# A change to a kernel

A Trainium2 kernel in Tile for eight cores. Each change is traced through the code before it is run; then its result is given, and at the end why.

## The inputs

From the reference program:

~~~python
D_MODEL = 1024
BATCH = 1
SEQ = 512
DEPTH = 2
N_BRANCH = 4
HEAD_DIM = 64
BRANCH_WIDTH = D_MODEL // N_BRANCH
N_HEADS = BRANCH_WIDTH // HEAD_DIM
NORM_EPS = 1e-6
RW_DECAY_LORA = 64
RW_AAA_LORA = 64
RW_GATE_LORA = 128
RW_DECAY_SCALE = 0.606531
RW_LN_EPS = 64e-5
SB_BLOCK = 128
RET_CHUNK = 128
RET_GN_EPS = 1e-5
ROPE_BASE = 10000.0
CONV_WIDTH = 31
CONV_LN_EPS = 1e-5
D_FF = 2816
N_EXPERTS = 8
TOP_K = 2
D_FF_EXPERT = 1408
MOE_BLOCK = 256
RW_IN = 3 * BRANCH_WIDTH + RW_DECAY_LORA + RW_AAA_LORA + RW_GATE_LORA
SB_IN = 3 * BRANCH_WIDTH
RET_IN = 4 * BRANCH_WIDTH
CONV_IN = 2 * BRANCH_WIDTH
N_IN = RW_IN + SB_IN + RET_IN + CONV_IN
MIX_SPLITS = [RW_IN, RW_IN + SB_IN, RW_IN + SB_IN + RET_IN]
RW_SPLITS = [BRANCH_WIDTH, 2 * BRANCH_WIDTH, 3 * BRANCH_WIDTH,
             3 * BRANCH_WIDTH + RW_DECAY_LORA, 3 * BRANCH_WIDTH + RW_DECAY_LORA + RW_AAA_LORA]
kernel_name = "hybrid_rwkv7_stickbreak_retnet_conformer_moe"
~~~

The reference program's inputs, by name, type and shape, before any split over the cores:

~~~text
x: bfloat16 [1, 512, 1024]
norm_mix: bfloat16 [2, 1024]
w_in: bfloat16 [2, 1024, 3328]
rw_mu: bfloat16 [2, 1024]
rw_w0: bfloat16 [2, 256]
rw_w2: bfloat16 [2, 64, 256]
rw_a0: bfloat16 [2, 256]
rw_a2: bfloat16 [2, 64, 256]
rw_g2: bfloat16 [2, 128, 256]
rw_k_k: bfloat16 [2, 256]
rw_k_a: bfloat16 [2, 256]
rw_r_k: bfloat16 [2, 4, 64]
rw_ln_w: bfloat16 [2, 256]
rw_ln_b: bfloat16 [2, 256]
sb_q_norm: bfloat16 [2, 64]
sb_k_norm: bfloat16 [2, 64]
ret_gn: bfloat16 [2, 256]
conv_dw: bfloat16 [2, 31, 256]
conv_b: bfloat16 [2, 256]
conv_ln_w: bfloat16 [2, 256]
conv_ln_b: bfloat16 [2, 256]
w_gate: bfloat16 [2, 4, 1024, 1024]
w_branch: bfloat16 [2, 4, 256, 1024]
w_out: bfloat16 [2, 1024, 1024]
norm_ffn: bfloat16 [2, 1024]
ffn_w1: bfloat16 [1, 1024, 2816]
ffn_w3: bfloat16 [1, 1024, 2816]
ffn_w2: bfloat16 [1, 2816, 1024]
router: bfloat16 [1, 1024, 8]
moe_w1: bfloat16 [1, 8, 1024, 1408]
moe_w3: bfloat16 [1, 8, 1024, 1408]
moe_w2: bfloat16 [1, 8, 1408, 1024]
~~~

## The kernel

This version passes the check below. Parts that the changes do not touch are left out, as marked.

~~~python
import numpy as np
import ml_dtypes
from concourse import mybir
import concourse.bass as bass
BF = mybir.dt.bfloat16
F32 = mybir.dt.float32
AF = mybir.ActivationFunctionType
OP = mybir.AluOpType
ALL = ("core_a", "core_b", "hbm")
GROUPS = [list(range(8))]
S = 512
D = 1024
# ... lines 13 to 24 left out
def _consts():
# ... lines 26 to 53 left out
    for r in range(8):
# ... lines 55 to 61 left out
        kk = np.arange(S)
# ... lines 63 to 74 left out
    ol = np.zeros((8, 128, 8), np.float32)
    for r in range(8):
        ol[r, :, :r] = 1
    c["onel"] = ol
# ... lines 79 to 94 stand in the diff
        def ps(shape=(128, 512), dt=F32, tag="po"):
            return PS.tile(list(shape), dt, name="bank_" + tag, tag=tag)
        def pr(shape=(128, 512), dt=F32):
            return ps(shape, dt, "pr")
        loads = {}
        def load(pool, name, shape, dt, src, eng=None, tag=None):
            t_ = pool.tile(list(shape), dt, name=name, tag=tag or name, bufs=2 if tag == "wi" else 1)
            loads[name] = (eng or nc.sync).dma_start(out=t_[:], in_=src)
            return t_
        def cload(name, dt, per_core=False):
            src = cd[name]
# ... lines 106 to 114 left out
        identb = cload("ident", BF)
        pcol = {}
        for nm in ("norm_mix", "norm_ffn"):
            t_ = CP.tile([128, 2, 8], BF, name="pb_" + nm)
            for l in range(2):
                (nc.sync if nm == "norm_mix" and l == 0 else nc.gpsimd).dma_start(
                    out=t_[:, l], in_=ins[nm][l].rearrange("(j p) -> p j", p=128))
            f_ = CP.tile([128, 2, 8], F32, name="pf_" + nm)
# ... lines 123 to 139 stand in the diff
            wi = WP.tile([128, 8, 1152], BF, name="wi", tag="wi", bufs=2)
            cols = [(0, 0, 64), (64, 256, 64), (128, 512, 64), (192, 1280, 64), (576, 2048, 64), (704, 1792, 64),
                    (832, 1024, 64), (896, 2560, 64), (960, 1536, 64), (1024, 2304, 64)]
            for dst, so, n in cols[:3]:
                nc.sync.dma_start(out=wi[:, :, dst:dst + n], in_=src[:, :, bass.ds(h64 + so, n)])
            nc.sync.dma_start(out=wi[:, :, 256:512], in_=src[:, :, 768:1024])
# ... lines 146 to 152 left out
            wc = WP.tile([128, 8, 2, 4, 32], BF, name="wc")
# ... lines 154 to 156 left out
        def load_params():
            def col(name, src, n, L=2, off=0, dyn=None, dst=None):
                t_ = CP.tile([128, L], BF, name="pb_" + name)
                a = src if dyn is None else src[:, bass.ds(dyn + off, n)]
                nc.gpsimd.dma_start(out=t_[0:n, :], in_=a.rearrange("l c -> c l"))
                f_ = CP.tile([128, L], F32, name="pf_" + name)
                V.tensor_copy(f_[0:n, :], t_[0:n, :])
                pcol[name] = f_
            mu = ins["rw_mu"]
            t_ = CP.tile([128, 4, 2], BF, name="pb_mu")
# ... lines 167 to 173 left out
            V.tensor_copy(muf[:], t_[:])
            omu = CP.tile([128, 4, 2], F32, name="omu")
            V.tensor_scalar(omu[:], muf[:], -1.0, 1.0, op0=OP.mult, op1=OP.add)
            pcol["mu"], pcol["omu"] = muf, omu
            for nm in ("rw_w0", "rw_a0", "rw_k_k", "rw_k_a", "rw_ln_w", "rw_ln_b", "ret_gn"):
                col(nm, ins[nm], 64, dyn=h64g)
# ... lines 180 to 186 stand in the diff
            V.tensor_scalar(ka[:], pcol["rw_k_a"][0:64], -0.5, 1.0, op0=OP.mult, op1=OP.add)
# ... lines 188 to 198 stand in the diff
            for l in range(2):
                for s in range(4):
                    st = (30 - s) % 4
                    n = 8 if s < 3 else 7
                    src = ins["conv_dw"][l][st:31:4, bass.ds(pidg * 32, 32)]
                    nc.gpsimd.dma_start(out=dwb[32 * s:32 * s + 32, l, 8 - n:8], in_=src.rearrange("m c -> c m"))
# ... lines 205 to 207 left out
        wi, wc = load_win(0)
# ... lines 209 to 228 left out
        sel4 = CP.tile([128, 32], F32, name="sel4")
        V.tensor_copy(sel4[:], identb[:, 0:32])
        for s in range(1, 4):
            V.tensor_tensor(sel4[:], sel4[:], identb[:, 32 * s:32 * s + 32], op=OP.add)
        def load_merge(l):
            wg = WP.tile([128, 4, 8, 128], BF, name="wg")
# ... lines 235 to 245 stand in the diff
        mergew = load_merge(0)
        oneh = cload("oneh", F32, True)
        onel = cload("onel", F32, True)
# ... lines 249 to 258 left out
        def allgather(dst, src):
            with tc.collective(replica_groups=GROUPS, shared_outs=[dst[:]], sems=1) as cc:
                (rv,) = cc.sems
                inc = cc.remote_dma_broadcast_einops(dst[:], src[:], remote_sem=rv, repeat="R p f -> S p R f")
                cc.wait_inc(rv, inc, acquire=[dst[:]])
        def alltoall(dst, src):
            with tc.collective(replica_groups=GROUPS, shared_outs=[dst[:]], sems=1) as cc:
# ... lines 266 to 274 stand in the diff
        hT = hTp[:, :, 2:S + 2]
        zero1 = CP.tile([128, 1], F32, name="zero1")
        V.memset(zero1[:], 0.0)
        def first_norm():
            ss = P.tile([128, 4], F32, name="ss0")
            rs = P.tile([128, 4], F32, name="rs0")
# ... lines 281 to 288 stand in the diff
            for j in range(8):
                p_ = ps((128, 512), BF)
                for b in range(4):
                    T.transpose(p_[:, 128 * b:128 * b + 128], xs[:, b, 128 * j:128 * j + 128], identb[:])
                if j % 2:
                    A.activation(hT[:, j], p_[:], AF.Copy, scale=pcol["norm_mix"][:, 0, j:j + 1])
                else:
                    V.tensor_scalar(hT[:, j], p_[:], pcol["norm_mix"][:, 0, j:j + 1], None, op0=OP.mult)
            p_ = ps((128, 512), BF)
            xo = P.tile([128, 4, 128], BF, name="xo", tag="send")
            V.tensor_copy(xo[:], xt[:, :, bass.ds(pidv * 128, 128)])
# ... lines 300 to 330 stand in the diff
            pc = lambda n, p=64: pcol[n][0:p, l:l + 1]
            f4 = lambda a: a.rearrange("p c t -> p (c t)")
# ... lines 333 to 351 stand in the diff
                for j in range(8):
                    T.matmul(p_[0:m], lhsT=wi[:, j, c0:c0 + m], rhs=hT[:, j], start=(j == 0), stop=(j == 7))
                return p_
# ... lines 355 to 361 stand in the diff
                A.activation(e[0:n], p_[0:n, 2:258], AF.Copy, scale=pcol["omu"][0:n, idx, l:l + 1])
                V.scalar_tensor_tensor(o[0:n], p_[0:n, 1:257], pcol["mu"][0:n, idx, l:l + 1], e[0:n], op0=OP.mult, op1=OP.add)
                return o
            rk = shifted(projh(0), 128, 0, t256("rk", p=128))
            wa = shifted(projh(256), 128, 2, t256("wa", p=128))
            pqg = projq(832)
            psk = proj(192, 64)
            gg = shifted(projh(384), 128, 3, t256("gg", p=128))
            vv = shifted(projh(128, 64), 64, 1, P.tile([64, 256], BF, name="vv"))
            r_ = rk[0:64]
            k_ = t256("k_")
# ... lines 373 to 397 stand in the diff
                V.tensor_copy(tw2[:], wa[64:128])
                pz = pr()
                T.matmul(pz[0:64, 0:256], lhsT=w2t[0:64], rhs=tw[0:64], start=True, stop=True)
                T.matmul(pz[0:64, 256:512], lhsT=a2t[0:64], rhs=tw2[:], start=True, stop=True)
                lw = t256("lw")
                A.activation(lw[:], pz[0:64, 0:256], AF.Tanh, scale=0.5, bias=pc("rw_w0"))
                ta = t256("ta")
                A.activation(ta[:], pz[0:64, 256:512], AF.Tanh, scale=0.5, bias=pc("rw_a0"))
# ... lines 406 to 413 stand in the diff
                A.activation(Pi[:], L_[:], AF.Exp, scale=-1.0)
                Pp = t256("Pp")
                V.tensor_tensor(Pp[:], L_[:], lw[:], op=OP.subtract)
                A.activation(Pp[:], Pp[:], AF.Exp)
                km = t256("km")
                V.tensor_scalar(km[:], ta[:], pc("rw_k_a"), pc("omka"), op0=OP.mult, op1=OP.add)
# ... lines 420 to 434 left out
                mtx = P.tile([128, 4096], BF, name="mtx", tag="big2")
                MT = mtx[:, 0:1024].rearrange("p (c q t) -> p c q t", c=2, q=4)
                xm = mtx[:, 1024:2048].rearrange("p (q c t) -> p q c t", q=4, c=2)
                tok = mtx[:, 2048:2560].rearrange("p (c q t) -> p c q t", c=2, q=4)
# ... lines 439 to 442 left out
                for q in range(1):
                    V.tensor_tensor(xm[:, q], pX[:], invm[:, q].unsqueeze(1).to_broadcast([128, 2, 128]), op=OP.mult)
                for c in range(2):
                    cs = slice(128 * c, 128 * c + 128)
                    p_ = pr()
                    arc = ar[:, c].rearrange("p a t -> p (a t)")
# ... lines 449 to 454 stand in the diff
                X, Xt = xm[:, 0], xt16
                Ti, Tti = b2("Ti0"), b2("Tti0")
                V.tensor_tensor(f4(Ti[:]), f4(X), id4[:], op=OP.add)
                V.tensor_tensor(f4(Tti[:]), f4(Xt[:]), id4[:], op=OP.add)
                ptA = pr((128, 2, 4, 64), BF)
# ... lines 460 to 468 left out
                for q in range(3):
# ... lines 470 to 475 left out
                    if q < 2:
                        A.activation(Xn[:], pn[:], AF.Copy)
                        A.activation(Xtn[:], pnt[:], AF.Copy)
                        X, Xt = Xn, Xtn
# ... lines 480 to 510 left out
                gh = b2("gh")
# ... lines 512 to 531 left out
                allgather(sg, se)
                pe = pr((128, 2, 128))
                for c in range(2):
# ... lines 535 to 547 stand in the diff
                gate = t256("gate", BF)
                A.activation(gate[:], pbg[0:64, 256:512], AF.Copy)
                s0 = P.tile([64, 64], BF, name="s0")
                V.tensor_scalar(s0[:], sg[:, bass.ds((pidv // 2) * 2, 1), :].rearrange("p o k -> p (o k)"), flag[:], None, op0=OP.mult)
                psC = pr((128, 64))
# ... lines 553 to 569 stand in the diff
                om = mix[:, 0:1536].bitcast(F32)
                at = mix[:, 1536:2304]
                for q, (o, n, co) in enumerate(((0, 256, 0), (256, 512, 257))):
                    p_ = ps()
                    T.matmul(p_[:, 0:n], lhsT=qs[:, 128 * q:128 * q + 128], rhs=ks[:, 0:n], start=True, stop=False)
                    T.matmul(p_[:, 0:n], lhsT=identb[:], rhs=sbneg[:, o:o + n], start=False, stop=True)
# ... lines 576 to 580 left out
                rq2 = t256("rq2", p=128)
                V.tensor_tensor(rq2[:], prq[:, 0:256], rotq[:], op=OP.mult)
                rq = t256("rq", BF)
                V.tensor_tensor(rq[:], rq2[0:64], rq2[64:128], op=OP.add)
                prk = proj(576)
                rk2 = ring("sf", "rk2", [128, S])
# ... lines 587 to 614 stand in the diff
                        T.matmul(pvt[:, b], lhsT=hT[:, j, 128 * b:128 * b + 128], rhs=wi[:, j, 960:1088], start=(j == 0), stop=(j == 7))
                vt = mix[:, 3072:3584].rearrange("p (b c) -> p b c", b=4)
                A.activation(vt, pvt[:], AF.Copy)
                ptt = ps((128, 6, 128), BF)
                for j in range(6):
                    T.transpose(ptt[:, j], at[:, 128 * j:128 * j + 128], identb[:])
# ... lines 621 to 627 left out
                qoff = [0, 0, 128, 128]
                coff = [0, 256, 512, 640]
                qn = [256, 256, 128, 128]
                rs_ = mix[:, 2304:3072]
                for js, o, n in (((0, 1), 0, 512), ((2, 3), 512, 256)):
                    p_ = ps()
# ... lines 634 to 702 stand in the diff
            for i in range(4):
                p_ = ps()
                pv_ = p_[:].rearrange("p (k b i) -> p b k i", k=4, b=2)
                for h in range(4):
                    if i == 0:
                        T.matmul(p_[:].rearrange("p (b t) -> p b t", b=2), lhsT=wb[0:64, 0, h],
                                 rhs=rb[0:64, 2 * h:2 * h + 2, 0:256], start=(h == 0), stop=(h == 3))
                    elif i < 3:
                        base, c0 = ((64, 0), (0, 256))[i - 1]
# ... lines 712 to 722 left out
            G.tensor_tensor(mg[2][:], mg[2][:], mg[3][:], op=OP.add)
            mb = ring("b1", "mb", [128, S], BF)
            V.tensor_tensor(mb[:], mg[0][:], mg[2][:], op=OP.add)
            rm = P.tile([128, 8, S], BF, name="rm", tag="big0")
            allgather(rm, mb)
            p_ = ps()
# ... lines 729 to 739 stand in the diff
            hid = P.tile([128, nt, S], BF, name="hid", tag="hid")
            for f in range(nt):
                m = min(128, nf - 128 * f)
                p1, p3 = ps(), ps()
                for j in range(8):
                    T.matmul(p1[0:m], lhsT=w1[:, j, 128 * f:128 * f + m], rhs=hT[:, j], start=(j == 0), stop=(j == 7))
                for j in range(8):
                    T.matmul(p3[0:m], lhsT=w3[:, j, 128 * f:128 * f + m], rhs=hT[:, j], start=(j == 0), stop=(j == 7))
                th = ring("sf", "fth", [128, S])
# ... lines 749 to 761 left out
            rx = P.tile([128, 8, S], BF, name="rx", tag="big2")
            alltoall(rx, sx)
            p_ = ps()
            for r in range(8):
                T.matmul(p_[:], lhsT=identb[:], rhs=rx[:, r], start=(r == 0), stop=(r == 7))
            V.scalar_tensor_tensor(xown[:], p_[:], 0.5, xown[:], op0=OP.mult, op1=OP.add)
# ... lines 768 to 775 stand in the diff
                    T.matmul(pl[:, b], lhsT=xg[:, j, 128 * b:128 * b + 128], rhs=rt2[:, j], start=(j == 0), stop=(j == 7))
            for b in range(4):
# ... lines 778 to 785 stand in the diff
            lgl, lg, mx, le, ge = t48("lgl"), t48("lg"), t48("mx"), t48("le"), t48("ge")
            V.tensor_copy(lgl[:], pl[:, :, 8:16])
            V.tensor_tensor(lg[:], pl[:, :, 0:8], lgl[:], op=OP.add)
            V.tensor_tensor(le[:], lg[:], oneh[:].unsqueeze(1).to_broadcast([128, 4, 8]), op=OP.mult)
            lo = t4("lo")
# ... lines 791 to 801 left out
            for b in range(1, 4):
                T.matmul(pp[:, b:4], lhsT=onesb[:], rhs=selb[:, 0:4 - b], start=False, stop=(b == 3))
            for b in range(4):
                T.matmul(pp[:, 4:5], lhsT=onesb[:], rhs=selb[:, b:b + 1], start=(b == 0), stop=(b == 3))
            pos = t4("pos")
            V.scalar_tensor_tensor(pos[:], pp[:, 0:4], 1.0, sel[:], op0=OP.add, op1=OP.mult)
# ... lines 808 to 816 stand in the diff
            V.scalar_tensor_tensor(gt_[:], lo[:], 2.0, mx[:, :, 0], op0=OP.mult, op1=OP.subtract)
            V.tensor_tensor(gt_[:], gt_[:], mx[:, :, 1], op=OP.subtract)
            V.tensor_tensor(gt_[:], gt_[:], rs[:], op=OP.mult)
            A.activation(gt_[:], gt_[:], AF.Tanh, scale=0.5)
            V.tensor_scalar(gt_[:], gt_[:], 0.25, 0.25, op0=OP.mult, op1=OP.add)
            sx = P.tile([128, 8, S], BF, name="sx", tag="big0")
            gain = pcol["norm_ffn"]
            def experts(s0, n, first):
# ... lines 825 to 850 left out
                for t0, m in ms:
# ... lines 852 to 854 left out
                    g_ = ring("b1", "pgt", [128, S], BF)
                    V.tensor_copy(g_[0:m], p_[0:m])
                    pgt.append(g_)
                for f in range(nt):
# ... lines 859 to 862 left out
                    th = ring("sf", "mth", [128, n])
# ... lines 864 to 887 left out
            for s0 in range(CAP, S, CAP):
                with tc.If(rc > s0):
                    experts(s0, min(CAP, S - s0), False)
            rx = P.tile([128, 8, S], BF, name="rx", tag="big2")
            alltoall(rx, sx)
            p_ = ps()
            for r in range(8):
# ... lines 895 to 904 stand in the diff
        norm_from(send_x(), pcol["norm_ffn"][:, 0])
        ffn(fw1, fw3, fw2, 352)
        xg = send_x()
        mw1 = load(WP, "mw1", [128, 8, 1408], BF, ins["moe_w1"][0, 0].rearrange("(j p) c -> p j c", p=128))
        mw3 = load(WP, "mw3", [128, 8, 1408], BF, ins["moe_w3"][0, 0].rearrange("(j p) c -> p j c", p=128))
# ... lines 910 to 912 left out
        V.tensor_tensor(rtf[:], rt[:], pcol["norm_ffn"][:, 1].unsqueeze(2).to_broadcast([128, 8, 8]), op=OP.mult)
        V.tensor_copy(rt2[:, :, 0:8], rtf[:])
        V.tensor_tensor(rt2[:, :, 8:16], rtf[:], rt2[:, :, 0:8], op=OP.subtract)
        lastn = norm_from(xg, pcol["norm_mix"][:, 1])
        tc.add_manual_dep(loads["mw1"].ins, lastn.ins.name, mybir.DependencyInfo(mybir.DependencyClass.Sync, mybir.DependencyReason.DATA), reason="after the exchange")
# ... lines 918 to 924 stand in the diff
            for j in range(8):
                T.transpose(p_[:, 128 * j:128 * j + 128], xf[:, j, 128 * b:128 * b + 128], identb[:])
            if b % 2:
                A.activation(ot[:, b], p_[:], AF.Copy)
# ... lines 929 to 931 left out
~~~

## The check

Each version is built for the chip and then run in the instruction-level simulator with its race detector on. The run must end, and the outputs must be finite and agree with the reference within bounds. A version can fail by a data race, a semaphore race, a deadlock, NaN or inf, wrong values, a read of memory that it has not written, or a refusal by the build. The simulator fills memory that was never written with NaN and refuses most reads of bytes that still belong to an earlier tile. Tile gives a tile its slot at its first write; tiles of one tag take their slots in the order in which the code first writes them, while other ready work may be reordered; a deadlock over slots is found when the kernel is built. The race detector takes semaphore waits and drains, with what follows from them, as order. Queue order serves between TensorE's matmuls and transposes, except in the row-tile case below; on another engine it does not order a compute instruction's write after an earlier compute instruction's read, whatever the distance. It also counts as data races, when nothing orders them, two engines on one PSUM bank and 32-partition quadrant, reads included; two matmuls from different row tiles of one tiling mode into one bank and quadrant; and two Pool instructions in which different Q7 cores both read or both write the same 16 partitions, the cores being counted from each operand's start partition. A wait on an engine's compute instruction covers its earlier compute instructions. Most reads of SBUF or PSUM bytes last written under another tensor's name are refused, padding included.

## Change 1, to the kernel above

~~~diff
--- before.py
+++ after.py
@@ -79,16 +79,17 @@
     c["ltri"] = lt.astype(bf)
     c["iota"] = np.tile(np.arange(192, dtype=np.float32), (128, 1)).astype(bf)
     return c
-def kernel(tc, ins, outs, dbg=None):
+def kernel(tc, ins, outs):
     nc = tc.nc
     V, A, G, T = nc.vector, nc.scalar, nc.gpsimd, nc.tensor
     pid = nc.sync.partition_id()
     pidv = nc.vector.partition_id()
     h64 = (pid // 2) * 64
-    b64 = (pidv % 2) * 64
     pidg = nc.gpsimd.partition_id()
     h64g = (pidg // 2) * 64
-    b256 = (pidv % 2) * 256
+    pidt = nc.tensor.partition_id()
+    o64 = (pidt % 2) * 64
+    o256 = (pidt % 2) * 256
     cd = {k: nc.inline_tensor(v, name="cst_" + k) for k, v in _consts().items()}
     with tc.sbuf_pool(name="cst", bufs=1) as CP, tc.sbuf_pool(name="wt", bufs=1) as WP, \
             tc.sbuf_pool(name="act", bufs=1) as P, tc.psum_pool(name="ps", bufs=4) as PS:
@@ -123,17 +124,12 @@
             for l in range(2):
                 V.tensor_copy(f_[:, l], t_[:, l])
             pcol[nm] = f_
-        onesf = CP.tile([128, 128], F32, name="onesf")
+        onesf = CP.tile([128, 1], F32, name="onesf")
         V.memset(onesf[:], 1.0)
-        nhalf = CP.tile([128, 4], F32, name="nhalf")
+        nhalf = CP.tile([128, 8], F32, name="nhalf")
         V.memset(nhalf[:], -0.5)
         onesb = CP.tile([128, 128], BF, name="onesb")
         V.memset(onesb[:], 1.0)
-        epsc = {}
-        for nm, v in (("n6", 1e-6), ("rw", 64e-5), ("n5", 1e-5), ("one", 1.0), ("l12", 0.5 * float(np.log(1e12)))):
-            e = CP.tile([128, 1], F32, name="eps_" + nm)
-            V.memset(e[:], v)
-            epsc[nm] = e
         w_in = ins["w_in"]
         def load_win(l):
             src = w_in[l].rearrange("(j p) c -> p j c", p=128)
@@ -180,7 +176,9 @@
             col("rw_r_k", ins["rw_r_k"].rearrange("l h c -> l (h c)"), 64, dyn=h64g)
             col("sb_q_norm", ins["sb_q_norm"], 64)
             col("sb_k_norm", ins["sb_k_norm"], 64)
-            col("conv_b", ins["conv_b"], 32, dyn=pidg * 32)
+            cvb = CP.tile([1, 2, 32], BF, name="cvb")
+            nc.gpsimd.dma_start(out=cvb[:], in_=ins["conv_b"][:, bass.ds(pidg * 32, 32)].unsqueeze(0))
+            pcol["conv_b"] = cvb
             for nm in ("rw_w0", "rw_a0"):
                 V.tensor_scalar(pcol[nm][0:64], pcol[nm][0:64], 0.5, None, op0=OP.mult)
             ka = CP.tile([64, 2], F32, name="omka")
@@ -188,11 +186,11 @@
             V.tensor_scalar(pcol["rw_k_a"][0:64], pcol["rw_k_a"][0:64], 0.5, None, op0=OP.mult)
             pcol["omka"] = ka
             for nm in ("conv_ln_w", "conv_ln_b"):
-                t_ = CP.tile([32, 2, 8], BF, name="pb_" + nm)
+                t_ = CP.tile([64, 2, 4], BF, name="pb_" + nm)
                 for l in range(2):
-                    nc.gpsimd.dma_start(out=t_[:, l], in_=ins[nm][l].rearrange("(j p) -> p j", p=32))
-                f_ = CP.tile([32, 2, 8], F32, name="pf_" + nm)
-                V.tensor_copy(f_[:], t_[:])
+                    nc.gpsimd.dma_start(out=t_[:, l], in_=ins[nm][l].rearrange("(j p) -> p j", p=64))
+                f_ = CP.tile([64, 2, 4], F32, name="pf_" + nm)
+                V.tensor_scalar(f_[:], t_[:], 0.5, None, op0=OP.mult)
                 pcol[nm] = f_
             dwb = CP.tile([128, 2, 8], BF, name="dwb")
             V.memset(dwb[:], 0.0)
@@ -235,11 +233,8 @@
             for i in range(4):
                 nc.sync.dma_start(out=wg[:, i], in_=ins["w_gate"][l, i].rearrange("(j p) c -> p j c", p=128))
             wb = WP.tile([128, 4, 4, 128], BF, name="wb")
-            for i, base in ((0, 0), (1, 64), (2, 0)):
+            for i, base in ((0, 0), (1, 64), (2, 0), (3, 64)):
                 nc.sync.dma_start(out=wb[base:base + 64, i], in_=ins["w_branch"][l, i].rearrange("(h p) c -> p h c", p=64))
-            for g in range(2):
-                nc.sync.dma_start(out=wb[64 + 32 * g:96 + 32 * g, 3],
-                                  in_=ins["w_branch"][l, 3, 128 * g:128 * g + 128, :].rearrange("(j p) c -> p j c", p=32))
             wo = WP.tile([128, 8, 128], BF, name="wo")
             nc.sync.dma_start(out=wo[:], in_=ins["w_out"][l].rearrange("(j p) c -> p j c", p=128))
             return wg, wb, wo
@@ -266,9 +261,19 @@
                 (rv,) = cc.sems
                 inc = cc.remote_dma_broadcast_einops(dst[:], src[:], remote_sem=rv, rearrange="R p S f -> S p R f")
                 cc.wait_inc(rv, inc, acquire=[dst[:]])
-        def rsqrt_ps(out, pst, scale, eps_ap, tmp):
-            A.activation(tmp, pst, AF.Ln, scale=scale, bias=eps_ap)
-            A.activation(out, tmp, AF.Exp, scale=-0.5)
+        def rsqrt_cols(src, n, nm):
+            r = P.tile([128, n], F32, name=nm)
+            hi = P.tile([128, n], BF, name=nm + "h")
+            lo = P.tile([128, n], BF, name=nm + "l")
+            G.tensor_tensor(r[:], src, nhalf[:, 0:n], op=OP.pow)
+            V.tensor_copy(hi[:], r[:])
+            V.tensor_tensor(lo[:], r[:], hi[:], op=OP.subtract)
+            return hi, lo
+        def bcast(out, parts, i0, n, m):
+            for i in range(n):
+                for k, r in enumerate(parts):
+                    T.matmul(out[:, 128 * i:128 * i + 128], lhsT=r[:, i0 + i:i0 + i + 1].to_broadcast([128, m]), rhs=identb[:],
+                             start=(k == 0), stop=(k == len(parts) - 1))
         xown = P.tile([128, S], F32, name="xown")
         hTp = P.tile([128, 8, S + 2], BF, name="hTp")
         V.memset(hTp[:, :, 0:2], 0.0)
@@ -281,8 +286,8 @@
             junk = P.tile([128, D], BF, name="junk", tag="big1")
             for b in range(4):
                 A.activation(junk[:], xt[:, b], AF.Square, accum_out=ss[:, b:b + 1])
-            A.activation(rs[:], ss[:], AF.Ln, scale=1.0 / D, bias=epsc["n6"][:])
-            A.activation(rs[:], rs[:], AF.Exp, scale=-0.5)
+            V.tensor_scalar(rs[:], ss[:], 1.0 / D, 1e-6, op0=OP.mult, op1=OP.add)
+            G.tensor_tensor(rs[:], rs[:], nhalf[:, 0:4], op=OP.pow)
             xs = P.tile([128, 4, D], BF, name="xs", tag="big2")
             for b in range(4):
                 V.tensor_scalar(xs[:, b], xt[:, b], rs[:, b:b + 1], None, op0=OP.mult)
@@ -300,31 +305,32 @@
             for b in range(4):
                 T.transpose(p_[:, 128 * b:128 * b + 128], xo[:, b], identb[:])
             V.tensor_copy(xown[:], p_[:])
+        def row_rs(xg, nm):
+            ss = P.tile([128, 4], F32, name=nm + "s")
+            V.reduce_sum(ss[:], xg[:, :, S:S + 8].bitcast(F32).rearrange("p r b -> p b r"), axis=mybir.AxisListType.X)
+            V.tensor_scalar(ss[:], ss[:], 1.0 / D, 1e-6, op0=OP.mult, op1=OP.add)
+            rs = P.tile([128, 4], F32, name=nm)
+            G.tensor_tensor(rs[:], ss[:], nhalf[:, 0:4], op=OP.pow)
+            return rs
         def norm_from(xg, gain):
-            sq = P.tile([128, 8, S], BF, name="sq", tag="big1")
+            rs = row_rs(xg, "nrs")
+            rsb = P.tile([128, 4], BF, name="nrsb")
+            V.tensor_copy(rsb[:], rs[:])
             xs = P.tile([128, 8, S], BF, name="xg2", tag="big2")
-            pss = ps()
             for j in range(8):
-                if j % 2:
-                    V.tensor_tensor(sq[:, j], xg[:, j], xg[:, j], op=OP.mult)
-                else:
-                    A.activation(sq[:, j], xg[:, j], AF.Square)
-                T.matmul(pss[:], lhsT=onesb[:], rhs=sq[:, j], start=(j == 0), stop=(j == 7))
-                V.tensor_scalar(xs[:, j], xg[:, j], gain[:, j:j + 1], None, op0=OP.mult)
-            lnt = ring("sf", "lnt", [128, S])
-            table_b()
+                V.tensor_scalar(xs[:, j], xg[:, j, 0:S], gain[:, j:j + 1], None, op0=OP.mult)
+            pb = pr()
+            bcast(pb, (rsb,), 0, 4, 128)
             rr = ring("b1", "rr", [128, S], BF)
-            rsqrt_ps(rr[:], pss[:], 1.0 / D, epsc["n6"][:], lnt[:])
+            A.activation(rr[:], pb[:], AF.Copy)
             for j in range(8):
                 last = V.tensor_tensor(hT[:, j], xs[:, j], rr[:], op=OP.mult)
             return last
-        RB = {"rf": 10, "sf": 5, "b1": 6, "rb": 12}
+        RB = {"rf": 10, "sf": 4, "b1": 6, "rb": 12}
         def ring(tag, name, shape, dt=F32):
             return P.tile(list(shape), dt, name=name, tag=tag, bufs=RB[tag])
         def t256(name, dt=F32, p=64, n=256):
             return ring("rf" if dt == F32 else "rb", name, [p, n], dt)
-        def table_b():
-            A.preload_act_table_set("natural_log_exp_and_others")
         def layer(l):
             w2t, a2t, g2t = lora
             wg, wb, wo = mergew
@@ -333,19 +339,27 @@
             v2 = lambda t_: t_.rearrange("p (c t) -> p c t", c=2)
             send = P.tile([128, S], BF, name="send", tag="send")
             mix = P.tile([128, 5632], BF, name="mix", tag="hid")
-            hx = P.tile([128, 8, 516], BF, name="hx", tag="big1")
-            hh = hx[:, :, 0:258]
-            hq = hx[:, :, 258:514]
-            for g in range(2):
-                V.tensor_copy(hh[:, 4 * g:4 * g + 4], hTp[:, 4 * g:4 * g + 4, bass.ds(b256, 258)])
-            for g in range(2):
-                for j in range(4 * g, 4 * g + 4):
-                    V.tensor_copy(hq[:, j].rearrange("p (k i) -> p k i", k=4),
-                                  hT[:, j].rearrange("p (k i) -> p k i", k=4)[:, :, bass.ds(b64, 64)])
+            def groupnorm(src, eps, nm, pool):
+                st = P.tile([128, 2, 6], F32, name=nm + "st")
+                mv = P.tile([128, 2, 2], F32, name=nm + "mv")
+                rs = P.tile([128, 2], F32, name=nm + "rs")
+                for c in range(2):
+                    V.bn_stats(st[:, c], src[:, c])
+                for c in range(2):
+                    V.bn_aggr(mv[:, c], st[:, c])
+                V.tensor_scalar(rs[:], mv[:, :, 1], eps, None, op0=OP.add)
+                G.tensor_tensor(rs[:], rs[:], nhalf[:, 0:2], op=OP.pow)
+                yn = ring("rb", nm, [128, 2, 64], BF)
+                for c in range(2):
+                    V.tensor_scalar(yn[:, c], src[:, c], mv[:, c, 0:1], rs[:, c:c + 1], op0=OP.subtract, op1=OP.mult)
+                pT = pool((128, 256), BF)
+                for c in range(2):
+                    T.transpose(pT[0:64, 128 * c:128 * c + 128], yn[:, c], identb[:])
+                return pT
             def projh(c0, m=128):
                 p_ = pr()
                 for j in range(8):
-                    T.matmul(p_[0:m, 0:258], lhsT=wi[:, j, c0:c0 + m], rhs=hh[:, j], start=(j == 0), stop=(j == 7))
+                    T.matmul(p_[0:m, 0:258], lhsT=wi[:, j, c0:c0 + m], rhs=hTp[:, j, bass.ds(o256, 258)], start=(j == 0), stop=(j == 7))
                 return p_
             def proj(c0, m=128):
                 p_ = ps()
@@ -355,7 +369,8 @@
             def projq(c0):
                 p_ = ps()
                 for j in range(8):
-                    T.matmul(p_[:, 0:256], lhsT=wi[:, j, c0:c0 + 128], rhs=hq[:, j], start=(j == 0), stop=(j == 7))
+                    T.matmul(p_[:, 0:256].rearrange("p (k i) -> p k i", k=4), lhsT=wi[:, j, c0:c0 + 128],
+                             rhs=hT[:, j].rearrange("p (k i) -> p k i", k=4)[:, :, bass.ds(o64, 64)], start=(j == 0), stop=(j == 7))
                 return p_
             def shifted(p_, n, idx, o):
                 e = t256("sh", p=128)
@@ -373,25 +388,26 @@
             V.tensor_copy(k_[:], rk[64:128])
             kk0 = t256("kk0")
             V.tensor_scalar(kk0[:], k_[:], pc("rw_k_k"), None, op0=OP.mult)
-            nsq = ring("sf", "nsq", [64, 512])
-            A.activation(nsq[:, 256:512], kk0[:], AF.Square)
-            A.activation(nsq[:, 0:256], pqg[0:64, 0:256], AF.Square)
-            ksq = ring("sf", "ksq", [64, 512])
-            A.activation(ksq[:], psk[0:64], AF.Square)
-            pn1 = pr()
-            T.matmul(pn1[0:64], lhsT=onesf[0:64, 0:64], rhs=nsq[:], start=True, stop=True)
-            pn2 = pr()
-            T.matmul(pn2[0:64], lhsT=onesf[0:64, 0:64], rhs=ksq[:], start=True, stop=True)
-            nrm = ring("sf", "nrm", [128, 512])
-            V.tensor_scalar(nrm[0:64, 0:256], pn1[0:64, 0:256], 1.0 / 64, 1e-6, op0=OP.mult, op1=OP.add)
-            V.tensor_scalar(nrm[0:64, 256:512], pn1[0:64, 256:512], 1e-24, 1e12, op0=OP.max, op1=OP.mult)
-            V.tensor_scalar(nrm[64:128], pn2[0:64], 1.0 / 64, 1e-6, op0=OP.mult, op1=OP.add)
-            A.activation(nrm[:], nrm[:], AF.Ln)
-            last_b = A.activation(nrm[:], nrm[:], AF.Exp, scale=-0.5)
+            ksq0 = t256("ksq0")
+            A.activation(ksq0[:], kk0[:], AF.Square)
+            pn1 = pr((128, 8))
+            for c in range(2):
+                T.matmul(pn1[:, c:c + 1], lhsT=ksq0[:, 128 * c:128 * c + 128], rhs=onesf[0:64, 0:1], start=True, stop=True)
+            ss1 = P.tile([128, 2], F32, name="ss1")
+            V.tensor_scalar(ss1[:], pn1[:, 0:2], 1e-24, None, op0=OP.max)
+            rkk1 = rsqrt_cols(ss1[:], 2, "rs1")
             sbx = P.tile([128, 2048], F32, name="sbx", tag="big0")
             qs = sbx[0:64, 0:256]
             ks = sbx[0:64, 256:768]
-            with tc.issue_after(last_b.ins):
+            qsq = sbx[0:64, 1540:1796]
+            rgt = P.tile([64, 256], BF, name="rgt")
+            A.activation(qsq, pqg[0:64, 0:256], AF.Square)
+            ksq = ring("sf", "ksq", [64, 512])
+            A.activation(ksq[:], psk[0:64], AF.Square)
+            A.activation(qs, pqg[0:64, 0:256], AF.Copy, scale=pc("sb_q_norm"))
+            A.activation(rgt[:], pqg[64:128, 0:256], AF.Copy)
+            V.tensor_scalar(ks, psk[0:64], pc("sb_k_norm"), None, op0=OP.mult)
+            if True:
                 tw = t256("tw", BF)
                 tw2 = t256("tw2", BF)
                 A.activation(tw[0:64], wa[0:64], AF.Tanh)
@@ -406,8 +422,10 @@
                 V.tensor_scalar(lw[:], lw[:], -0.5 * 0.606531, -0.5 * 0.606531, op0=OP.mult, op1=OP.add)
                 L_ = t256("L_")
                 V.tensor_tensor_scan(L_[:], scanm[:], lw[:], 0.0, op0=OP.mult, op1=OP.add)
+                pkb = pr()
+                bcast(pkb[0:64], rkk1, 0, 2, 64)
                 kk = t256("kk")
-                V.scalar_tensor_tensor(kk[:], kk0[:], 1e6, nrm[0:64, 256:512], op0=OP.mult, op1=OP.mult)
+                V.tensor_tensor(kk[:], kk0[:], pkb[0:64, 0:256], op=OP.mult)
                 Pc = t256("Pc")
                 A.activation(Pc[:], L_[:], AF.Exp)
                 Pi = t256("Pi")
@@ -449,6 +467,31 @@
                     T.matmul(p_[:, 0:256], lhsT=be[:, cs], rhs=arc, start=True, stop=True)
                     T.matmul(p_[:, 256:512], lhsT=ke[:, cs], rhs=arc, start=True, stop=True)
                     V.tensor_tensor(MT[:, c].rearrange("p a t -> p (a t)"), p_[:], mask4[:], op=OP.mult)
+                pa_, pb_ = ps(), ps()
+                for k, p_ in ((1, pb_), (0, pa_)):
+                    for j in range(8):
+                        T.matmul(p_[:], lhsT=wc[:, j, k].rearrange("p s c -> p (s c)"), rhs=hT[:, j], start=(j == 0), stop=(j == 7))
+                th = ring("b1", "cth", [128, S], BF)
+                A.activation(th[:], pb_[:], AF.Tanh, scale=0.5)
+                u0 = ring("b1", "u0", [128, S], BF)
+                V.scalar_tensor_tensor(u0[:], th[:], 1.0, pa_[:], op0=OP.add, op1=OP.mult)
+                u4 = P.tile([128, 32 + S], BF, name="u4")
+                G.memset(u4[:], 0.0)
+                for s in range(4):
+                    G.tensor_copy(u4[32 * s:32 * s + 32, 32 + s:32 + S], u0[32 * s:32 * s + 32, 0:S - s])
+                dwl = P.tile([128, 8, 32], BF, name="dwl")
+                for m in range(8):
+                    G.tensor_scalar(dwl[:, m], sel4[:], pcol["dw"][:, l, 7 - m:8 - m], None, op0=OP.mult)
+                pcv = ps((128, 8, 32))
+                for s in range(8):
+                    for m in range(8):
+                        o = 32 - 4 * m + 64 * s
+                        T.matmul(pcv[0:64, s], lhsT=u4[:, o:o + 64], rhs=dwl[:, m], start=(m == 0), stop=False)
+                    T.matmul(pcv[0:64, s], lhsT=onesb[0:1, 0:64], rhs=pcol["conv_b"][:, l], start=False, stop=True)
+                cu = P.tile([64, 8, 32], BF, name="cu")
+                A.activation(cu[:], pcv[0:64], AF.Copy)
+                cr = P.tile([64, 8, 32], BF, name="cr")
+                alltoall(cr, cu)
                 b2 = lambda nm: ring("rb", nm, [128, 2, 128], BF)
                 xt16 = b2("xt16")
                 V.tensor_tensor(xt16[:], MT[:, :, 0], v2(bd16[:]), op=OP.mult)
@@ -535,13 +578,13 @@
                     T.matmul(pe[0:64, c], lhsT=gh[:, c, 0:64], rhs=MT[:, c, 1], start=True, stop=True)
                 E = P.tile([64, 2, 128], BF, name="E")
                 V.tensor_tensor(E[:], pe[0:64], ar[:, :, 1], op=OP.add)
-                rkk = t256("rkk")
+                rkk = t256("rkk", BF)
                 V.scalar_tensor_tensor(rkk[:], r_, pc("rw_r_k"), kp[:], op0=OP.mult, op1=OP.mult)
                 tg = t256("tg", BF, p=128)
                 A.activation(tg[:], gg[:], AF.Tanh, scale=0.5)
                 V.tensor_scalar(tg[:], tg[:], 0.5, 0.5, op0=OP.mult, op1=OP.add)
                 pbg = pr()
-                T.matmul(pbg[0:64, 0:256], lhsT=onesf[0:64, 0:64], rhs=rkk[:], start=True, stop=True)
+                T.matmul(pbg[0:64, 0:256], lhsT=onesb[0:64, 0:64], rhs=rkk[:], start=True, stop=True)
                 T.matmul(pbg[0:64, 256:512], lhsT=g2t[:], rhs=tg[:], start=True, stop=True)
                 bon = t256("bon")
                 V.tensor_tensor(bon[:], pbg[0:64, 0:256], vb, op=OP.mult)
@@ -553,17 +596,51 @@
                 T.matmul(psC[0:64], lhsT=phi[:, 0], rhs=s0[:], start=True, stop=True)
                 s1 = P.tile([64, 64], BF, name="s1")
                 V.scalar_tensor_tensor(s1[:], psC[0:64], pend[:, 0:1], st1f[:], op0=OP.mult, op1=OP.add)
-                py = pr((128, 2, 128))
-                for c in range(2):
-                    T.matmul(py[0:64, c], lhsT=tok[:, c, 1], rhs=MT[:, c, 3], start=True, stop=False)
-                    T.matmul(py[0:64, c], lhsT=gh[:, c, 64:128], rhs=MT[:, c, 1], start=False, stop=False)
-                    T.matmul(py[0:64, c], lhsT=(s0, s1)[c][:], rhs=E[:, c], start=False, stop=True)
-                yr = mtx[0:64, 2560:3584].bitcast(F32)
-                ylast = A.activation(yr[:, 0:256], f4(py[0:64]), AF.Copy)
-                V.scalar_tensor_tensor(qs, pqg[0:64, 0:256], pc("sb_q_norm"), nrm[0:64, 0:256], op0=OP.mult, op1=OP.mult)
-                V.scalar_tensor_tensor(ks, psk[0:64], pc("sb_k_norm"), nrm[64:128], op0=OP.mult, op1=OP.mult)
-                rgt = t256("rgt")
-                V.tensor_copy(rgt[:], pqg[64:128, 0:256])
+                py = pr((128, 2, 64))
+                for c in range(2):
+                    T.matmul(py[:, c], lhsT=MT[:, c, 3], rhs=tok[:, c, 1], start=True, stop=False)
+                    T.matmul(py[:, c], lhsT=MT[:, c, 1], rhs=gh[:, c, 64:128], start=False, stop=False)
+                    T.matmul(py[:, c], lhsT=E[:, c], rhs=(s0, s1)[c][:], start=False, stop=True)
+                bg = t256("bg")
+                V.scalar_tensor_tensor(bg[:], bon[:], pc("rw_ln_b"), gate[:], op0=OP.add, op1=OP.mult)
+                glw = t256("glw")
+                V.tensor_scalar(glw[:], gate[:], pc("rw_ln_w"), None, op0=OP.mult)
+                pyT = groupnorm(py, 64e-5, "gy", pr)
+                V.tensor_tensor(glw[:], pyT[0:64, 0:256], glw[:], op=OP.mult)
+                V.tensor_tensor(send[0:64, 0:256], glw[:], bg[:], op=OP.add)
+                cst = P.tile([64, 6], F32, name="cst")
+                cmv = P.tile([64, 2], F32, name="cmv")
+                crf = cr[:].rearrange("p r c -> p (r c)")
+                V.bn_stats(cst[:], crf)
+                V.bn_aggr(cmv[:], cst[:])
+                crs = P.tile([64, 1], F32, name="crs")
+                V.tensor_scalar(crs[:], cmv[:, 1:2], 1e-5, None, op0=OP.add)
+                G.tensor_tensor(crs[:], crs[:], nhalf[0:64, 0:1], op=OP.pow)
+                cn = t256("cn", BF)
+                V.tensor_scalar(cn[:], crf, cmv[:, 0:1], crs[:], op0=OP.subtract, op1=OP.mult)
+                pct = ps((128, 4, 64), BF)
+                for q in range(4):
+                    T.transpose(pct[0:64, q], cn[:, 64 * q:64 * q + 64], identb[0:64, 0:64])
+                ch = ring("rf", "ch", [64, 4, 64])
+                V.tensor_tensor(ch[:], pct[0:64], pcol["conv_ln_w"][:, l].unsqueeze(2).to_broadcast([64, 4, 64]), op=OP.mult)
+                V.tensor_tensor(ch[:], ch[:], pcol["conv_ln_b"][:, l].unsqueeze(2).to_broadcast([64, 4, 64]), op=OP.add)
+                cth = ring("rf", "cth2", [64, 4, 64])
+                A.activation(cth[:], ch[:], AF.Tanh)
+                V.scalar_tensor_tensor(send[64:128, 256:512].rearrange("p (q f) -> p q f", q=4), cth[:], 1.0, ch[:], op0=OP.add, op1=OP.mult)
+                pn2 = ps((128, 8))
+                for c in range(2):
+                    T.matmul(pn2[:, c:c + 1], lhsT=qsq[:, 128 * c:128 * c + 128], rhs=onesf[0:64, 0:1], start=True, stop=True)
+                for c in range(4):
+                    T.matmul(pn2[:, 2 + c:3 + c], lhsT=ksq[:, 128 * c:128 * c + 128], rhs=onesf[0:64, 0:1], start=True, stop=True)
+                ss2 = P.tile([128, 6], F32, name="ss2")
+                V.tensor_scalar(ss2[:], pn2[:, 0:6], 1.0 / 64, 1e-6, op0=OP.mult, op1=OP.add)
+                rqk = rsqrt_cols(ss2[:], 6, "rs2")
+                pqb = ps()
+                bcast(pqb[0:64], rqk, 0, 2, 64)
+                V.tensor_tensor(qs, qs, pqb[0:64, 0:256], op=OP.mult)
+                pkb2 = ps()
+                bcast(pkb2[0:64], rqk, 2, 4, 64)
+                V.tensor_tensor(ks, ks, pkb2[0:64], op=OP.mult)
                 C = sbx[:, 768:1538]
                 V.memset(C[:, 256:257], 1.0)
                 V.memset(C[:, 769:770], 1.0)
@@ -587,28 +664,6 @@
                 V.tensor_tensor(rk2[:], prk[:], rot[:], op=OP.mult)
                 rkr = ring("b1", "rkr", [64, S], BF)
                 V.tensor_tensor(rkr[:], rk2[0:64], rk2[64:128], op=OP.add)
-                pa_, pb_ = ps(), ps()
-                for k, p_ in ((1, pb_), (0, pa_)):
-                    for j in range(8):
-                        T.matmul(p_[:], lhsT=wc[:, j, k].rearrange("p s c -> p (s c)"), rhs=hT[:, j], start=(j == 0), stop=(j == 7))
-                th = ring("b1", "cth", [128, S], BF)
-                A.activation(th[:], pb_[:], AF.Tanh, scale=0.5)
-                u0 = ring("b1", "u0", [128, S], BF)
-                V.scalar_tensor_tensor(u0[:], th[:], 1.0, pa_[:], op0=OP.add, op1=OP.mult)
-                u4 = P.tile([128, 32 + S], BF, name="u4")
-                G.memset(u4[:], 0.0)
-                for s in range(4):
-                    V.tensor_copy(u4[32 * s:32 * s + 32, 32 + s:32 + S], u0[32 * s:32 * s + 32, 0:S - s])
-                dwl = P.tile([128, 8, 32], BF, name="dwl")
-                for m in range(8):
-                    G.tensor_scalar(dwl[:, m], sel4[:], pcol["dw"][:, l, 7 - m:8 - m], None, op0=OP.mult)
-                pcv = ps()
-                for m in range(8):
-                    T.matmul(pcv[0:32], lhsT=dwl[:, m], rhs=u4[:, 32 - 4 * m:32 - 4 * m + S], start=(m == 0), stop=(m == 7))
-                cu = ring("b1", "cu", [32, S], BF)
-                A.activation(cu[:], pcv[0:32], AF.Identity, bias=pcol["conv_b"][0:32, l:l + 1])
-                cr = P.tile([32, 8, 64], BF, name="cr")
-                alltoall(cr, cu[:].rearrange("p (s f) -> p s f", s=8))
                 pvt = ps((128, 4, 128))
                 for b in range(4):
                     for j in range(8):
@@ -634,69 +689,25 @@
                     for j in js:
                         T.matmul(p_[:, coff[j] % 512:coff[j] % 512 + qn[j]], lhsT=rkr[:, 128 * j:128 * j + 128], rhs=rq[:, qoff[j]:256], start=True, stop=True)
                     V.tensor_tensor(rs_[:, o:o + n], p_[:, 0:n], retd[:, o:o + n], op=OP.mult)
-                pro = ps()
+                pro = ps((128, 2, 64))
                 for j in range(4):
-                    T.matmul(pro[0:64, qoff[j]:256], lhsT=vt[:, j, 64:128], rhs=rs_[:, coff[j]:coff[j] + qn[j]], start=(j == 0), stop=(j == 3))
-                A.activation(yr[:, 256:512], pro[0:64, 0:256], AF.Copy)
+                    T.matmul(pro[:, 1], lhsT=rs_[:, coff[j] + qn[j] - 128:coff[j] + qn[j]], rhs=vt[:, j, 64:128], start=(j == 0), stop=(j == 3))
+                for j in range(2):
+                    T.matmul(pro[:, 0], lhsT=rs_[:, coff[j]:coff[j] + 128], rhs=vt[:, j, 64:128], start=(j == 0), stop=(j == 1))
                 tgt = t256("tgt")
                 A.activation(tgt[:], rgt[:], AF.Tanh, scale=0.5)
                 V.scalar_tensor_tensor(tgt[:], tgt[:], 1.0, rgt[:], op0=OP.add, op1=OP.mult)
                 V.tensor_scalar(tgt[:], tgt[:], pc("ret_gn"), 0.5, op0=OP.mult, op1=OP.mult)
+                prT = groupnorm(pro, 1e-5, "gr", ps)
+                V.tensor_tensor(send[0:64, 256:512], prT[0:64, 0:256], tgt[:], op=OP.mult)
                 gts = []
                 for i in range(4):
                     p_ = ps()
                     for j in range(8):
                         T.matmul(p_[:], lhsT=wg[:, i, j], rhs=hT[:, j], start=(j == 0), stop=(j == 7))
                     g_ = mix[:, 3584 + 512 * i:4096 + 512 * i]
-                    glast = A.activation(g_, p_[:], AF.Tanh, scale=0.5)
+                    A.activation(g_, p_[:], AF.Tanh, scale=0.5)
                     gts.append(g_)
-                pm = ps()
-                for r in range(8):
-                    T.matmul(pm[0:32, 0:64], lhsT=onesb[0:32, 0:32], rhs=cr[:, r], start=(r == 0), stop=(r == 7))
-                cm = P.tile([32, 64], F32, name="cm")
-                V.tensor_scalar(cm[:], pm[0:32, 0:64], -1.0 / 256, None, op0=OP.mult)
-                cc_ = ring("sf", "cc_", [32, 8, 64])
-                V.tensor_tensor(cc_[:], cr[:], cm[:].unsqueeze(1).to_broadcast([32, 8, 64]), op=OP.add)
-                csq = ring("sf", "csq", [32, 8, 64])
-                A.activation(csq[:], cc_[:], AF.Square)
-                pv2 = ps()
-                for r in range(8):
-                    T.matmul(pv2[0:32, 0:64], lhsT=onesf[0:32, 0:32], rhs=csq[:, r], start=(r == 0), stop=(r == 7))
-                pm2 = pr()
-                T.matmul(pm2[0:64, 256:512], lhsT=onesf[0:64, 0:64], rhs=yr[:, 256:512], start=True, stop=True)
-                T.matmul(pm2[0:64, 0:256], lhsT=onesf[0:64, 0:64], rhs=yr[:, 0:256], start=True, stop=True)
-                yc = ring("sf", "yc", [64, 512])
-                V.scalar_tensor_tensor(yc[:], pm2[0:64], -1.0 / 64, yr, op0=OP.mult, op1=OP.add)
-                ysq = ring("sf", "ysq", [64, 512])
-                sqi = A.activation(ysq[:], yc[:], AF.Square)
-                pv3 = pr()
-                T.matmul(pv3[0:64], lhsT=onesf[0:64, 0:64], rhs=ysq[:], start=True, stop=True)
-            with tc.issue_after(sqi.ins), tc.issue_after(glast.ins):
-                table_b()
-                crs = P.tile([32, 64], F32, name="crs")
-                A.activation(crs[:], pv2[0:32, 0:64], AF.Ln, scale=1.0 / 256, bias=epsc["n5"][0:32])
-                A.activation(crs[:], crs[:], AF.Exp, scale=-0.5)
-                V.tensor_tensor(cc_[:], cc_[:], crs[:].unsqueeze(1).to_broadcast([32, 8, 64]), op=OP.mult)
-                V.tensor_tensor(cc_[:], cc_[:], pcol["conv_ln_w"][:, l].unsqueeze(2).to_broadcast([32, 8, 64]), op=OP.mult)
-                V.tensor_tensor(cc_[:], cc_[:], pcol["conv_ln_b"][:, l].unsqueeze(2).to_broadcast([32, 8, 64]), op=OP.add)
-                cth = ring("sf", "cth2", [32, 8, 64])
-                V.tensor_scalar(cth[:], cc_[:], -1.0, 40.0, op0=OP.mult, op1=OP.min)
-                A.activation(cth[:], cth[:], AF.Exp)
-                A.activation(cth[:], cth[:], AF.Ln, bias=epsc["one"][0:32])
-                A.activation(cth[:], cth[:], AF.Exp, scale=-1.0)
-                for g in range(2):
-                    V.tensor_tensor(send[64 + 32 * g:96 + 32 * g, 256:512].rearrange("p (j f) -> p j f", j=4),
-                                    cc_[:, 4 * g:4 * g + 4], cth[:, 4 * g:4 * g + 4], op=OP.mult)
-                A.activation(ysq[:, 0:256], pv3[0:64, 0:256], AF.Ln, scale=1.0 / 64, bias=epsc["rw"][0:64])
-                A.activation(ysq[:, 256:512], pv3[0:64, 256:512], AF.Ln, scale=1.0 / 64, bias=epsc["n5"][0:64])
-                A.activation(ysq[:], ysq[:], AF.Exp, scale=-0.5)
-                V.tensor_tensor(yc[:], yc[:], ysq[:], op=OP.mult)
-                V.tensor_scalar(yc[:, 0:256], yc[:, 0:256], pc("rw_ln_w"), pc("rw_ln_b"), op0=OP.mult, op1=OP.add)
-                V.tensor_tensor(yc[:, 0:256], yc[:, 0:256], bon[:], op=OP.add)
-                V.tensor_tensor(send[0:64, 0:256], yc[:, 0:256], gate[:], op=OP.mult)
-                V.tensor_tensor(send[0:64, 256:512], yc[:, 256:512], tgt[:], op=OP.mult)
-            if dbg == "send" and l == 0:
-                return send
             rb = P.tile([128, 8, S], BF, name="rb", tag="big0")
             allgather(rb, send)
             mg = []
@@ -729,11 +740,20 @@
             for j in range(8):
                 T.matmul(p_[:], lhsT=wo[:, j], rhs=rm[:, j], start=(j == 0), stop=(j == 7))
             V.scalar_tensor_tensor(xown[:], p_[:], 0.5, xown[:], op0=OP.mult, op1=OP.add)
-        def send_x():
-            xb = ring("b1", "xb", [128, S], BF)
-            V.tensor_copy(xb[:], xown[:])
-            xg = P.tile([128, 8, S], BF, name="xg", tag="big0")
-            allgather(xg, xb)
+        def send_x(final=False):
+            n = S if final else S + 8
+            xb = P.tile([128, S + 8], BF, name="xb")
+            if not final:
+                sq = ring("b1", "xsq", [128, S], BF)
+                A.activation(sq[:], xown[:], AF.Square)
+                p_ = pr((128, 4))
+                for b in range(4):
+                    T.matmul(p_[:, b:b + 1], lhsT=sq[:, 128 * b:128 * b + 128], rhs=onesb[:, 0:1], start=True, stop=True)
+            V.tensor_copy(xb[:, 0:S], xown[:])
+            if not final:
+                V.tensor_copy(xb[:, S:S + 8].bitcast(F32), p_[:])
+            xg = P.tile([128, 8, n], BF, name="xg", tag="big0")
+            allgather(xg, xb[:, 0:n])
             return xg
         def ffn(w1, w3, w2, nf):
             nt = (nf + 127) // 128
@@ -768,8 +788,7 @@
         CAP = 192
         def moe(xg, rt2, w1, w3, w2):
             xtok = P.tile([128, 4, D], BF, name="xtok", tag="big1")
-            ss = P.tile([128, 4], F32, name="mss")
-            junk = P.tile([128, D], BF, name="mjunk", tag="big2")
+            rs = row_rs(xg, "mrs")
             pl = pr((128, 4, 16))
             for b in range(4):
                 for j in range(8):
@@ -778,8 +797,10 @@
                 p_ = ps((128, 1024), BF)
                 for j in range(8):
                     T.transpose(p_[:, 128 * j:128 * j + 128], xg[:, j, 128 * b:128 * b + 128], identb[:])
-                V.tensor_copy(xtok[:, b], p_[:])
-                A.activation(junk[:], p_[:], AF.Square, accum_out=ss[:, b:b + 1])
+                if b % 2:
+                    A.activation(xtok[:, b], p_[:], AF.Copy)
+                else:
+                    V.tensor_copy(xtok[:, b], p_[:])
             t4 = lambda nm, dt=F32: P.tile([128, 4], dt, name=nm)
             t48 = lambda nm: P.tile([128, 4, 8], F32, name=nm)
             bc = lambda a: a.unsqueeze(2).to_broadcast([128, 4, 8])
@@ -808,9 +829,6 @@
             V.tensor_scalar(pos[:], pos[:], -1.0, None, op0=OP.add)
             cnt = P.tile([128, 1], mybir.dt.int32, name="cnt")
             V.tensor_copy(cnt[:], pp[:, 4:5])
-            rs = t4("mrs")
-            V.tensor_scalar(rs[:], ss[:], 1.0 / D, 1e-6, op0=OP.mult, op1=OP.add)
-            G.tensor_tensor(rs[:], rs[:], nhalf[:], op=OP.pow)
             for b in range(4):
                 V.max(mx[:, b], lg[:, b])
             gt_ = t4("gt_")
@@ -895,10 +913,7 @@
                 T.matmul(p_[:], lhsT=identb[:], rhs=rx[:, r], start=(r == 0), stop=(r == 7))
             V.tensor_tensor(xown[:], xown[:], p_[:], op=OP.add)
         first_norm()
-        r = layer(0)
-        if dbg == "send":
-            nc.sync.dma_start(out=outs[0][0, 0:128, 0:512], in_=r[:])
-            return
+        layer(0)
         wi, wc = load_win(1)
         lora = load_lora(1)
         mergew = load_merge(1)
@@ -918,7 +933,7 @@
         layer(1)
         mw2 = load(WP, "mw2", [128, 11, D], BF, ins["moe_w2"][0, 0].rearrange("(j p) c -> p j c", p=128), tag="wi")
         moe(send_x(), rt2, mw1, mw3, mw2)
-        xf = send_x()
+        xf = send_x(True)
         ot = P.tile([128, 4, D], BF, name="ot", tag="big1")
         for b in range(4):
             p_ = ps((128, 1024), BF)
~~~

### Trace

1. Hunks in diff order.
- `dbg` leaves. `b64`/`b256` (Vector registers) become `o64`/`o256` (Tensor registers).
- `onesf` shrinks to [128,1], `nhalf` grows to [128,8], and `epsc` goes.
- `conv_b` becomes a [1,2,32] row. `conv_ln_*` become [64,2,4], halved.
- `wb[64:128, 3]` takes the layout of the other branches.
- `rsqrt_ps` is replaced by `rsqrt_cols` and `bcast`. `first_norm` uses a Pool pow.
- `row_rs` is new. `norm_from` uses it. `sf` goes from 5 to 4 slots.
- `hx` goes. `groupnorm` is new. `projh`/`projq` read `hTp`/`hT` at register offsets.
- The q/k norms move to columns. The conv moves before the triangular inverse; its `u4` copies go from V to G.
- `py` and `pro` are transposed. The conv norm is token-major.
- `send_x` carries four fp32 sums in 8 extra bf16 columns. `moe` uses `row_rs`.

2. Removed names. Is `onesf[0:64, 0:64]` still read? Every printed use is now `onesf[0:64, 0:1]` or has moved to `onesb`. The printed `epsc`, `table_b`, `hh` and `hq` uses all go. Lines left out cannot be checked.

3. `projh`: `hTp[:, j, bass.ds(o256, 258)]`. With o256 = 0 the columns are 0..257; with 256 they are 256..513, and `hTp` has 514. `projq` at o64 = 64 takes 64..127 of each 128. Both stay in bounds, and the register belongs to the issuing engine.

4. `rsqrt_cols` and `bcast`. `pn1[:, c:c+1]` is [128,1] from `ksq0[:, 128c:128c+128]` (K=64, M=128), one complete matmul per column. The second `start` clears bits but not data, as the Trainium skill's PSUM page states, so column 0 survives. In `bcast`, `r[:, i]` broadcast against `identb` gives out[m,n] = r[n]; hi plus lo accumulate as one group before i advances. The Pool pow reads SBUF `ss1`, not PSUM. The clamp 1e-24 yields 1e12, finite. This closes.

5. `send_x` and `row_rs`. Does `xb` carry unwritten columns? In the ordinary case columns 0:512 and 512:520 are both written. In the final case only 0:512 are written, and `xb[:, 0:n]` sends 512. `p_[:, b]` holds this core's channel sum for token 128b+t. The view `xg[:, :, S:S+8]` as F32 is [128,8,4], rearranged to `p b r` and summed over the eight ranks. Row starts are 1040r+1024 bytes, a multiple of 4. The scale 1/D and 1e-6 follow. This is right.

6. Conv arithmetic. At s=0, m=0, o=32; at s=3, m=4, o=208; at s=7, m=7, o=452, ending at 516, inside 544. Output [64 tokens, 32 channels] per s is 1024 bytes, one bank. Groups run one after another, so `start` harms no open group. The bias matmul is `onesb[0:1, 0:64]` by [1,32]. It uses a smaller row tile than the K=128 ones, hence another tiling mode from row 0; the stated rule concerns one tiling mode. The exchange gives `cr[t, R, c]`, channel 32R+c. `pct` block q holds channel 64q+p, matching `conv_ln_*` with p=64 and `wb[64+p, 3, q]`. With `ch` = h/2, (tanh(ch)+1)·ch is silu(h). The values are right.

7. `py` and `pro`. Swapping operands gives [token, 64]. For `pro[:, 1]`, j=0 takes 128:256, j=1 384:512, j=2 512:640, j=3 640:768; for `pro[:, 0]`, j=0 takes 0:128 and j=1 256:384. These are the right query blocks. `bg + yn·glw` equals the old (yn·w+b+bon)·gate.

8. PSUM slots and rings. In tag `po`, `pqg` and `psk` are drained by ACT and V soon after, before `pcv` takes a slot. Each transposed group output is read at once. In `sf`, `ksq` is held until `pn2`, one of four slots; the other printed users are short. `bg`, `glw`, `ch` and `cth2` enter `rf` at the tail, where the early tiles are mostly dead. No cycle shows.

9. The Pool copies:
`G.memset(u4[:], 0.0)`,
`G.tensor_copy(u4[32 * s:32 * s + 32, 32 + s:32 + S], u0[32 * s:32 * s + 32, 0:S - s])`,
`G.tensor_scalar(dwl[:, m], sel4[:], ...)`.
Cores count from each operand's start partition. The memset and the `dwl` instructions start at 0: core 2 serves 32..47, core 3 48..63, core 6 96..111.
- s=0: cores 0 and 1 on 0..31, agreeing with the full-width instructions.
- s=1: core 0 on 32..47 and core 1 on 48..63.
- s=2: core 0 on 64..79.
- s=3: core 0 on 96..111 and core 1 on 112..127.

10. Is memset against copy ordered? Both write `u4`, a tracked WAW, so Tile has a dependency from which to make a wait. The Trainium skill's GPSIMD page says consecutive Pool instructions are no barrier between cores and a wait is needed; that pair may receive one.

11. Is copy s=1 ordered against `dwl`? The copy reads `u0` and writes `u4`; `tensor_scalar` reads `sel4` and `pcol["dw"]` and writes `dwl`. They share no bytes, so no RAW, WAR or WAW edge exists and no wait follows from data. Yet copy s=1 reads and writes 32..47 with core 0, while `dwl` reads and writes 32..47 with core 2. By the check this is a data race.

12. Can another wait order them? If `dwl` runs first, while the copies await `u0`, the copies wait on V's `u0` instruction. That one waits on `th` and `pa_`, none of which waits on `dwl`. A wait on the memset covers only what precedes the memset. If the copies run first, `dwl` waits on parameter loads and, in layer 1, on earlier matmul reads of `dwl`; neither follows these copies. Either order leaves at least the last `dwl` or the first one next to the copies unordered. In the earlier version the copies were on V, and the printed Pool compute operands all started at partition 0, so no such pair arose.

13. Other Pool neighbours. `rsqrt_cols` for `rs1` precedes through V's `hi`, then V's `u0`, if V keeps that order. The pow for `crs` follows the exchange, which follows `pcv` and so the copies. The `gy` pow has no printed data link to the copies, a second possible pair.

14. Weighing. Arithmetic, shapes, bounds and slot order close. The moved copies at partitions 32, 64 and 96 meet full-width Pool instructions on other cores with no dependency to produce a wait, on either issue order. Unless the scheduler itself separates Pool instructions of different core mapping, the race detector should report a data race in layer 0's conv.

Verdict before the run: it fails with a data race (chance of passing: 27 in 100).

### Result

The version produced NaN or inf.

~~~text
concourse.bass_interp.WorkerFailure: Worker process crashed during simulation: 1 (exit code 1), 3 (exit code 1), 4 (exit code 1), 5 (exit code 1), 6 (exit code 1), 7 (exit code 1), 8 (exit code 1)
Worker 1 raised bass_rust.NonfiniteError: xb_1170 has 4 nan elements, 0.006009615384615385%
(The other workers' errors are in this exception's `raised`, and on stderr.)
~~~

## Trying a fix

The message is worker 1's: "xb_1170 has 4 nan elements, 0.006009615384615385%". Four elements at that share make 66560 = 128 * 520, the tile `xb` of `send_x`, taken as bf16. The change set this off with `V.tensor_copy(xb[:, S:S + 8].bitcast(F32), p_[:])`: each of the 128 * 4 fp32 sums becomes two adjacent bf16 elements, and `allgather(xg, xb[:, 0:n])` sends them as bf16. A low half holds mantissa bits; 254 of its 65536 patterns are bf16 NaN, so about two in 512 are expected even from finite sums. Four, and no error listed for worker 2, fit that. Trace step 5 checked the layout, not these halves. A repair that keeps the bf16 send has to send sums whose every bf16 element is a number and keep their accuracy: a rounded part and a remainder fill the same eight columns. `row_rs`, the only printed reader of the sums, serves both receivers.

~~~diff
--- before.py
+++ after.py
@@ -308,5 +308,7 @@
         def row_rs(xg, nm):
             ss = P.tile([128, 4], F32, name=nm + "s")
-            V.reduce_sum(ss[:], xg[:, :, S:S + 8].bitcast(F32).rearrange("p r b -> p b r"), axis=mybir.AxisListType.X)
+            s8 = P.tile([128, 8], F32, name=nm + "s8")
+            V.reduce_sum(s8[:], xg[:, :, S:S + 8].rearrange("p r b -> p b r"), axis=mybir.AxisListType.X)
+            V.tensor_tensor(ss[:], s8[:, 0:4], s8[:, 4:8], op=OP.add)
             V.tensor_scalar(ss[:], ss[:], 1.0 / D, 1e-6, op0=OP.mult, op1=OP.add)
             rs = P.tile([128, 4], F32, name=nm)
@@ -752,5 +754,6 @@
             V.tensor_copy(xb[:, 0:S], xown[:])
             if not final:
-                V.tensor_copy(xb[:, S:S + 8].bitcast(F32), p_[:])
+                V.tensor_copy(xb[:, S:S + 4], p_[:])
+                V.tensor_tensor(xb[:, S + 4:S + 8], p_[:], xb[:, S:S + 4], op=OP.subtract)
             xg = P.tile([128, 8, n], BF, name="xg", tag="big0")
             allgather(xg, xb[:, 0:n])
~~~

Columns 512:516 carry rounded sums and 516:520 their remainders, all finite for finite sums; `row_rs` adds both over eight ranks, with about sixteen bits kept. The subtract has one PSUM and one SBUF input. The new tiles take 32 bytes per partition each. The larger risk is a fault the stop hid: layer 1's Pool copies into `u4` at partitions 32, 64 and 96 beside full-width Pool instructions, or wrong values later. The NaN should go; the whole check is less sure. Chance of passing: 60 in 100.

The patched version passed the check.

The pass confirms that the stored sums are now finite as bf16 and accurate enough, and that the Pool copies named in the forecast drew no report. It does not show which access had raised the error; the patched version was not run on a chip. The patch removes the bf16 NaN patterns that the simulator rejects, giving up part of the sums' fp32 precision and adding one instruction in each of `send_x` and `row_rs`. It satisfies the check; no fault that a chip would meet is shown in the fp32 form that it replaces. No other printed place needs it. The hunks passed together; neither was tested alone.

## Why change 1 failed

The deciding rule is that the simulator tests a source such as this send's for NaN in the dtype of the view through which it is read: the send reads `xb[:, 0:n]` without a `bitcast`, so as bf16, whatever a `bitcast` view wrote there. Before the change the printed `xb` took a bf16 copy of `xown` and nothing else, so each element was an ordinary rounded number. That version, which passed, also wrote fp32 values into the bf16 tile `mtx` through `yr`, but every printed read of them used the F32 view; such a view is not refused by itself.

The printed code only copies these bytes and restores F32 in `row_rs`; the other printed reads stop at column 512. Nothing printed would change the bytes on a chip; the objection shown is the simulator's.

The trace in hindsight. Step 5 went wrong. It quoted the F32 view, checked that 1040r+1024 is a multiple of 4, and ended "This is right". The printed `xb = P.tile([128, S + 8], BF, name="xb")`, the bf16 send `xb[:, 0:n]` and the check's word on NaN showed the question to ask: what does each half-word mean as bf16?

Steps 9 to 14 forecast a Pool race between the shifted `u4` copies and `dwl`. The patched version keeps those lines and passed, so that run reported no such race. Step 12's claim that either order leaves a reportable pair is therefore not borne out. That step also passed over the chain that step 13 names: if the `dwl` instructions are issued before the `rs1` pow, V's `hi` waits on that pow and so covers them, and the copies, which wait on V's `u0`, follow if V issues `hi` before `u0`. Which order was issued, and what ordered or exempted the pair, is not shown, and the pass settles nothing for the chip.

Step 6 has a slip without effect: 1024 bytes per partition is `pcv` for all eight values of s, and one s takes 128.

To carry over. When a change packs fp32 bits into a bf16 tile through `bitcast`, ask whether the simulator tests any access under the bf16 dtype: the low halves of finite fp32 values can read as NaN or inf. Correct offsets and a matching F32 view at the receiver do not answer that.
